# A change to a kernel

A Trainium2 kernel in raw Bass. Each change is traced through the code before it is run; then its result is given, and at the end why.

## The inputs

From the reference program:

~~~python
D_MODEL = 1024
BATCH = 1
SEQ = 1024
DEPTH = 1
DEC_BATCH = 1
DEC_SEQ = 256
PAST_LEN = 128
N_ATT_HEADS = 4
ATT_HEAD_DIM = 64
ATT_V_DIM = 2 * ATT_HEAD_DIM
ROT_DIM = ATT_HEAD_DIM // 4
ROPE_THETA = 500000.0
Q_BLOCK = 128
ATT_QK_W = N_ATT_HEADS * 2 * ATT_HEAD_DIM
ATT_V_W = N_ATT_HEADS * ATT_V_DIM
HY_WIDTH = 512
FILTER_EMB = 33
FILTER_HIDDEN = 64
DECAY_TARGET = 1e-2
FAST_DECAY_PCT = 0.3
SLOW_DECAY_PCT = 1.5
N_BRANCH = 2
IN_W = 2 * ATT_QK_W + ATT_V_W + 3 * HY_WIDTH + N_BRANCH * D_MODEL
N_MEM = 256
X_HEADS = 4
X_HEAD_DIM = D_MODEL // X_HEADS
N_EXPERTS = 16
EC_CAPACITY_FACTOR = 2
EXPERT_FF = 1024
EPS = 1e-6
kernel_name = "hybrid_diffattn_hyena_ec_encoder"
F32 = jnp.float32
~~~

The reference program's inputs, by name, type and shape:

~~~text
x_prompt: float32 [1, 1024, 1024]
x_sample: float32 [1, 256, 1024]
mem_prompt: float32 [1, 256, 1024]
mem_sample: float32 [1, 256, 1024]
norm_mix: float32 [1, 1024]
w_in: float32 [1, 1024, 5120]
lambda_q1: float32 [1, 64]
lambda_k1: float32 [1, 64]
lambda_q2: float32 [1, 64]
lambda_k2: float32 [1, 64]
subln: float32 [1, 128]
w_br_attn: float32 [1, 512, 1024]
hy_conv_w: float32 [1, 3, 1536]
hy_conv_b: float32 [1, 1536]
filt_w1: float32 [1, 33, 64]
filt_b1: float32 [1, 64]
filt_w2: float32 [1, 64, 64]
filt_b2: float32 [1, 64]
filt_w3: float32 [1, 64, 1024]
filt_freq: float32 [1, 64]
filt_bias: float32 [1, 512]
w_br_hyena: float32 [1, 512, 1024]
w_out: float32 [1, 1024, 1024]
norm_x: float32 [1, 1024]
norm_mem: float32 [1, 1024]
w_xq: float32 [1, 1024, 1024]
w_xkv: float32 [1, 1024, 2048]
w_xo: float32 [1, 1024, 1024]
norm_ffn: float32 [1, 1024]
w_router: float32 [1, 1024, 16]
w_exp_gate: float32 [1, 16, 1024, 1024]
w_exp_up: float32 [1, 16, 1024, 1024]
w_exp_down: float32 [1, 16, 1024, 1024]
norm_final: float32 [1024]
~~~

## The kernel

This version passes the check below. Parts that the changes do not touch are left out, as marked.

~~~python
from contextlib import ExitStack
import numpy as np
import concourse.bass as bass
from concourse import mybir
F32 = mybir.dt.float32
U32 = mybir.dt.uint32
BF16 = mybir.dt.bfloat16
ACT = mybir.ActivationFunctionType
ALU = mybir.AluOpType
AX = mybir.AxisListType
P = 128
D = 1024
KD = D // P
LP, LS = 1024, 256
T = LP + LS
NTP, NTS = LP // P, LS // P
NT = NTP + NTS
CHUNKS = [(0, 512), (512, 512), (1024, 256)]
HEADS, DH, DV = 4, 64, 128
ROT = DH // 4
HY = 512
HG = HY // P
EMB, FH = 33, 64
COL_K, COL_V, COL_HY = 512, 1024, 1536
COL_GA, COL_GB = 3072, 4096
NMEM = 256
XH, XD = 4, 256
NE, FF = 16, 1024
CP, CS = 2 * LP // NE, 2 * LS // NE
CE = CP + CS
EPS = 1e-6
LAM_INIT = 0.2
PI_LOW = 3.1415925
INV_2PI = float(np.float32(1 / (2 * np.pi)))
TWO_PI_A = 6.28125
TWO_PI_B = float(2 * np.pi - 6.28125)
ROUND = 12582912.0
V_MIX, V_X, V_MEM, V_FFN = 0, 8, 16, 24
V_CW, V_CB, V_FB, V_SUB, V_FREQ, V_B1, V_B2 = 32, 68, 80, 84, 85, 86, 87
NV = 88
def shape_tables():
    f = np.float32
    def order(n):
        return np.concatenate([np.arange(0, n, 2), np.arange(1, n, 2)])
# ... lines 45 to 65 left out
    def rows(m):
        kinds, n, w = m.shape
        return np.ascontiguousarray(m.reshape(kinds, n // P, P, w).transpose(2, 0, 1, 3).astype(f))
# ... lines 69 to 74 left out
    perm = np.zeros((P, P), f)
# ... lines 76 to 89 left out
    def __init__(self, eng, sem):
        self.eng, self.sem, self.base, self.n = eng, sem, 0, 0
    def inc(self, ins):
        ins.then_inc(self.sem, 1)
        self.n += 1
    def value(self):
        return self.base + self.n
    def wait(self):
        self.eng.wait_ge(self.sem, self.base + self.n)
    def enter(self, i, per):
        self.start, self.per = self.base + self.n, per
        self.base, self.n = i * per + (self.start - per), 0
    def leave(self, passes):
        assert self.n == self.per, (self.n, self.per)
        self.base, self.n = 0, self.start + passes * self.per
SEMS = """dve_step vec_zero vec_in vec_tr vec_ready const_in feat_in decay_in fwd_in inv_in
# ... lines 106 to 119 left out
def encoder_kernel(nc, a, out_p, out_s):
    def rows_of(p, s, t, n):
        return (p if t < n else s)[(t % n) * P:(t % n + 1) * P, :]
# ... lines 123 to 125 left out
    w_in = a["w_in"][0]
    acc = nc.dram_tensor("residual_rows", [T, D], F32, kind="Internal").ap()
    hn = nc.dram_tensor("normed_rows", [T, D], F32, kind="Internal").ap()
    acc_quarters = acc.rearrange("t (j n) -> (t j) n", j=4)
    with ExitStack() as ctx:
        sem = {n: ctx.enter_context(nc.semaphore(n)) for n in SEMS}
        arena = ctx.enter_context(nc.sbuf_tensor("arena", [P, 204 * 256], F32))
        PS = ctx.enter_context(nc.psum_tensor("banks", [P, 8, 512], F32))
        def at(kb, *dims):
            n = int(np.prod(dims))
            v = arena[:, int(kb * 256):int(kb * 256) + n]
            if len(dims) == 2:
                v = v.rearrange("p (a b) -> p a b", a=dims[0])
            if len(dims) == 3:
                v = v.rearrange("p (a b c) -> p a b c", a=dims[0], b=dims[1])
            return v
        def small(name, shape, dt=F32):
            return ctx.enter_context(nc.sbuf_tensor(name, shape, dt))
        vec, ident, perm = small("vec", [P, NV]), small("ident_sb", [P, P]), small("perm_sb", [P, P])
# ... lines 145 to 147 left out
        att = small("att", [P, 2, 4, 4])
        lam = small("lam", [P, 4])
# ... lines 150 to 156 left out
        UT = at(0, KD, T)
        SF, DF = at(0, NT, HY), at(20, NT, HY)
        DEC = at(60, NT, HY)
        KS = at(80, 5, 4, HY)
        TAP = at(80, 2, 2, HY)
        FWD, FWDS = at(120, 4, 4, 512), at(152, 4, P)
        FEAT, W3F, H1, H2 = at(154, T), at(159, 2 * HY), at(163, T), at(168, T)
        ARG, RND, W1F, W2F, VROW = at(173, T), at(178, T), at(183, P), at(183.5, P), at(184, P)
        HACC, HAB = at(186, 2, HY), at(192, 4, HY).rearrange("p (r s) c -> p r s c", r=2)
        XS = [at(182 + 4 * i, D) for i in range(3)]
        XN = [at(194 + 4 * i, D) for i in range(2)]
        SQJ = at(202, D // 2).bitcast(BF16)
        Z = at(40, HG, T)
        ZT = at(60, NT, HY)
        RAW, CX, CH = [at(166, LP + LS + 4), at(171.25, LP + LS + 4)], at(176.5, T), at(182, T)
        RAW0, CX0 = at(68, LP + LS + 4), at(73.25, T)
        HYW = [at(154 + 4 * i, KD, P) for i in range(3)] + [at(60, KD, P), at(64, KD, P)]
        TEF, TE, AB, TT = at(60, 2, HY), at(188, 2, HY), at(192, 4, HY), at(200, 2, HY)
        INV, INVS = at(154, 4, 4, 512), at(186, 4, P)
        V, AO, AT = at(80, NT, HY), at(60, NT, HY), at(100, HEADS, T)
        WV, COS, SIN = at(120, KD, HY), at(136, LP), at(140, LP)
        PP = [[at(120 + 8 * i + 4 * c, LP) for c in range(2)] for i in range(2)]
        WT = [at(144 + 4 * i, KD, P) for i in range(2)]
        WQ, WK = at(154, KD, P), at(158, KD, P)
        QRAW, KRAW, QT, K0, K1, RT = (at(162 + 5 * i, T) for i in range(6))
        LAMV = at(152, 4, DH)
        SQ = at(120, NT, HY)
        MT = at(60, KD, T)
        MGW = [(at(120 + 12 * b, KD, P), at(124 + 12 * b, KD, P), at(128 + 12 * b, HG, P), at(130 + 12 * b, HG, P))
               for b in range(2)]
        SG, TM = at(144, 2, 2, HY), at(152, 2, 2, HY)
        WO = at(160, KD, D)
        X = at(0, NT, D)
        U2T = at(100, KD, T)
        MEMT, MS = at(40, KD, 2 * NMEM), [at(56, D), at(96, D)]
        WXV, VM = at(60, KD, D), at(172, 4, D)
        XQW, XKW = [at(156 + 8 * b, KD, P) for b in range(2)], [at(160 + 8 * b, KD, P) for b in range(2)]
        QX, KX = at(60, KD, T), at(140, KD, 2 * NMEM)
        XP, PT = [at(156 + 4 * i, XH, NMEM) for i in range(2)], [at(164 + 4 * i, 2 * XH, P) for i in range(2)]
        OT = at(100, KD, T)
        WXO = [at(40, KD, 512), at(140, KD, 512)]
        HT = at(60, KD, T)
        LG, AF = at(156, NT, NE), at(157, T)[0:NE]
        VAL, IDX = at(162, CE)[0:NE], at(163, CE)[0:NE].bitcast(U32)
        SLOT_I, SLOT_V = at(164, P + CS + P)[0:NE], at(166, P + CS + P)[0:NE]
        RM = at(168, 2, 16)
        WG, WU, WD = [at(0, KD, 512), at(32, KD, 512)], [at(16, KD, 512), at(48, KD, 512)], [at(64, KD, 512), at(80, KD, 512)]
        XE, XES = at(100, D), at(104, D)[0:CS]
        XET, HE = at(112, KD, CE), at(117, KD, CE)
        SL = at(122, 2, CE)
        YP, YS = at(124, D), at(128, 256)
        GROW = at(130, D)
        FIN = [at(4 * t, D) for t in range(NT)]
        def blocked(dram, c0, n):
            return dram[:, bass.ds(c0, n)].rearrange("(k p) c -> p k c", p=P)
        def bank4(b):
            return PS[:, b, :].rearrange("p (a c) -> p a c", a=4)
        def wide(v, n):
            return v.unsqueeze(2).to_broadcast([v.shape[0], v.shape[1], n])
# ... lines 216 to 218 left out
        def taps_summed(r):
            return 2 * (r + 1) - 1 - (r >= NTP)
        def dft_read(q):
            return (4 * q if q < 5 else 20 + 20 * (q - 5)) + 4
        DFT_ALL = 20 + 5 * 20
        N_X, N_MEM, N_FFN = NT, 2 * NT, 2 * NT + 4
        NORMED = N_FFN + NT
        tiles = [slice(t * P, (t + 1) * P) for t in range(NT)]
        def keys(i):
            return (0, LP) if i < NTP else (LP, LS)
        def w_blocks(i):
            return (2 * i if i < NTP else 2 * NTP + (i - NTP)), (2 if i < NTP else 1)
        W_HEAD = 2 * NTP + NTS
        block = ctx.enter_context(nc.Block())
        @block.sync
        def _(sp):
# ... lines 235 to 243 left out
            sp.dma_start(ident[:, :], a["ident"]).then_inc(sem["const_in"], 16)
            sp.dma_start(perm[:, :], a["perm"]).then_inc(sem["const_in"], 16)
# ... lines 246 to 268 left out
            for g in range(HG):
# ... lines 270 to 273 left out
                if g >= 2:
                    sp.wait_ge(sem["hy_mm"], 3 * (2 * HG + g - 1))
                sp.dma_start(HYW[3 + g % 2], blocked(w_in, COL_HY + P * g, P)).then_inc(sem[f"hy_in_{g % 2}"], 16)
            sp.wait_ge(sem["inv_mm"], 3 * HG)
            sp.dma_start(WQ, blocked(w_in, 0, P)).then_inc(sem["wq_in"], 16)
            sp.dma_start(WK, blocked(w_in, COL_K, P)).then_inc(sem["wk_in"], 16)
            with sp.Fori(1, HEADS) as h:
                sp.wait_ge(sem["qk_mm"], h * 6)
                sp.dma_start(WQ, blocked(w_in, h * P, P)).then_inc(sem["wq_in"], 16)
                sp.dma_start(WK, blocked(w_in, h * P + COL_K, P)).then_inc(sem["wk_in"], 16)
            def merge_load(B, b):
                ga, gb, wa, wh = MGW[b]
                s = sem[f"mg_in_{b}"]
                sp.dma_start(ga, blocked(w_in, B * P + COL_GA, P)).then_inc(s, 16)
                sp.dma_start(gb, blocked(w_in, B * P + COL_GB, P)).then_inc(s, 16)
                sp.dma_start(wa, blocked(a["w_br_attn"][0], B * P, P)).then_inc(s, 16)
                sp.dma_start(wh, blocked(a["w_br_hyena"][0], B * P, P)).then_inc(s, 16)
            sp.wait_ge(sem["sub_ready"], 1)
            merge_load(0, 0)
            merge_load(1, 1)
            sp.dma_start(WO, blocked(a["w_out"][0], 0, D)).then_inc(sem["wo_in"], 16)
# ... lines 295 to 399 left out
        def _(pe):
            def product(out, pairs):
                for n, (l, r) in enumerate(pairs):
                    last = pe.matmul(out, l, r, start=(n == 0), stop=(n == len(pairs) - 1))
                return last
            def wait(name, v):
                pe.wait_ge(sem[name], v)
# ... lines 407 to 445 left out
            def turn_rows(q):
                wait("xn_ready", q + 1)
                for half in range(2):
                    if q >= 1:
                        wait("ut_ready", 2 * (q - 1) + half + 1)
                    for k in range(4):
                        last = pe.transpose(PS[:, 6 + half, k * P:(k + 1) * P], XN[q % 2][:, tiles[4 * half + k]], ident[:, :])
                    last.then_inc(sem["xn_tr"], 1)
# ... lines 454 to 505 left out
            wait("wv_in", 16)
            for t in range(NT):
                if t >= 2:
                    wait("v_ready", t - 1)
                product(PS[:, 6 + t % 2, :], [(UT[:, k, tiles[t]], WV[:, k, :]) for k in range(KD)]).then_inc(sem["v_mm"], 1)
            def head(h, first):
                wait("wq_in", h * 16 + 16)
                if first:
                    wait("raw_ready", 3 * HG)
                    wait("inv_used", HG)
                    wait("rope_in", 32)
                else:
                    wait("exp_ready", h * 20)
                for part, w in enumerate((WQ, WK)):
                    if part:
                        wait("wk_in", h * 16 + 16)
                        if not first:
                            wait("wt_ready", h * W_HEAD)
                    for n, (c0, cn) in enumerate(CHUNKS):
                        product(PS[:, 3 * part + n, 0:cn], [(w[:, k, :], UT[:, k, c0:c0 + cn]) for k in range(KD)]
                                ).then_inc(sem["qk_mm"], 1)
                for part, raw in enumerate((QRAW, KRAW)):
                    wait("raw_qk", h * 6 + (3 * part + 3))
                    for n, (c0, cn) in enumerate(CHUNKS):
                        product(PS[:, 3 * part + n, 0:cn], [(perm[:, :], raw[:, c0:c0 + cn])]).then_inc(sem["pm_mm"], 1)
                wait("q_roped", h + 1)
                wait("k_roped", h * 2 + 2)
                def scores(i):
                    k0, kn = keys(i)
                    for c, kk in enumerate((K0, K1)):
                        if i >= 1:
                            wait("exp_ready", h * 20 + (2 * i - 1 + c))
                        for n in range(0, kn, 512):
                            m = min(512, kn - n)
                            last = product(PS[:, 2 * c + n // 512, 0:m], [(QT[:, tiles[i]], kk[:, k0 + n:k0 + n + m])])
                        last.then_inc(sem["s_mm"], 1)
                def values(i):
                    k0, kn = keys(i)
                    before, groups = w_blocks(i)
                    wait("w_ready", h * NT + (i + 1))
                    for g in range(groups):
                        if i >= 1 or g >= 1:
                            prior = before + g if i > NTP or (i == NTP) else before + g - 1
                            if prior > 0:
                                wait("wt_ready", h * W_HEAD + prior)
                        for m in range(4 * g, min(4 * g + 4, kn // P)):
                            last = pe.transpose(PS[:, 4 + g, (m % 4) * P:(m % 4 + 1) * P], PP[i % 2][0][:, tiles[m]], ident[:, :])
                        last.then_inc(sem["w_tr"], 1)
                    if i >= 2:
                        wait("o_ready", h * NT + (i - 1))
                    wait("wt_ready", h * W_HEAD + (before + groups))
                    product(PS[:, 6 + i % 2, 0:P],
                            [(WT[i % 2][:, m, :], V[:, k0 // P + m, bass.ds(h * P, P)]) for m in range(kn // P)]
                            ).then_inc(sem["pv_mm"], 1)
                scores(0)
                for i in range(NT):
                    if i + 1 < NT:
                        scores(i + 1)
                    values(i)
            head(0, True)
            with pe.Fori(1, HEADS) as h:
                wait("o_ready", h * NT)
                head(h, False)
            wait("o_ready", HEADS * NT)
            wait("sub_ready", 1)
            for q in range(3 * HEADS):
                h, n = q // 3, q % 3
                if q >= 8:
                    wait("at_ready", q - 7)
                for t in range(4 * n, min(4 * n + 4, NT)):
                    last = pe.transpose(PS[:, q % 8, (t % 4) * P:(t % 4 + 1) * P], AO[:, t, tiles[h]], ident[:, :])
                last.then_inc(sem["sub_tr"], 1)
            wait("at_ready", 3 * HEADS)
            def merge(B, b, first):
                wait(f"mg_in_{b}", (B - b) * 32 + 64)
                ga, gb, wa, wh = MGW[b]
                for n, (c0, cn) in enumerate(CHUNKS):
                    s = 4 * ((b + n) % 2)
                    if not (first and 3 * b + n < 2):
                        wait("m_ready", B * 3 + (n - 1))
                    product(PS[:, s, 0:cn], [(ga[:, k, :], UT[:, k, c0:c0 + cn]) for k in range(KD)])
                    product(PS[:, s + 1, 0:cn], [(gb[:, k, :], UT[:, k, c0:c0 + cn]) for k in range(KD)])
                    product(PS[:, s + 2, 0:cn], [(wa[:, k, :], AT[:, k, c0:c0 + cn]) for k in range(HG)])
                    product(PS[:, s + 3, 0:cn], [(wh[:, k, :], Z[:, k, c0:c0 + cn]) for k in range(HG)]).then_inc(sem["mg_mm"], 1)
            wait("hz_ready", HG)
            merge(0, 0, True)
# ... lines 592 to 596 left out
            wait("wo_in", 16)
            for q in range(2 * NT):
# ... lines 599 to 601 left out
                product(PS[:, q % 6, :], [(MT[:, k, tiles[t]], WO[:, k, n * 512:(n + 1) * 512]) for k in range(KD)]
# ... lines 603 to 749 left out
        def _(act):
# ... lines 751 to 778 left out
            def raw_out(b, raw, first_bank):
                for n, off in enumerate((1, 513, LP + 3)):
                    cn = CHUNKS[n][1]
                    act.wait_ge(sem["hy_mm"], 3 * b + n + 1)
                    last = act.copy(raw[:, off:off + cn], PS[:, first_bank + n, 0:cn])
                last.then_inc(sem["raw_ready"], 1)
# ... lines 785 to 802 left out
            act.wait_ge(sem["lam_sum"], 2)
            act.activation(lam[:, 2:4], lam[:, 0:2], ACT.Exp).then_inc(sem["lam_exp"], 1)
            for t in range(NT):
                act.wait_ge(sem["v_mm"], t + 1)
                act.copy(V[:, t, :], PS[:, 6 + t % 2, :]).then_inc(sem["v_ready"], 1)
            def head(h, first):
                for part, raw in enumerate((QRAW, KRAW)):
                    if not first:
                        act.wait_ge(sem["k_roped"], h * 2)
                    for n, (c0, cn) in enumerate(CHUNKS):
                        act.wait_ge(sem["qk_mm"], h * 6 + (3 * part + n + 1))
                        act.copy(raw[:, c0:c0 + cn], PS[:, 3 * part + n, 0:cn]).then_inc(sem["raw_qk"], 1)
                def exps(i):
                    kn = keys(i)[1]
                    before, groups = w_blocks(i - 2) if i >= 2 else (0, 0)
                    for c in range(2):
                        act.wait_ge(sem["smax_ready"], h * 20 + (2 * i + c + 1))
                        if i >= 2:
                            act.wait_ge(sem["w_tr"], h * W_HEAD + (before + groups))
                        elif not first:
                            act.wait_ge(sem["w_tr"], h * W_HEAD)
                        s = PS[:, 2 * c:2 * c + 2, :].rearrange("p b n -> p (b n)")[:, 0:kn]
                        act.activation(PP[i % 2][c][:, 0:kn], s, ACT.Exp, bias=att[:, i % 2, 1, c:c + 1], scale=DH ** -0.5,
                                       accum_out=att[:, i % 2, 2, c:c + 1]).then_inc(sem["exp_ready"], 1)
                def maps(i):
                    before, groups = w_blocks(i)
                    kn = keys(i)[1]
                    for g in range(groups):
                        act.wait_ge(sem["w_tr"], h * W_HEAD + (before + g + 1))
                        if i >= 2:
                            act.wait_ge(sem["pv_mm"], h * NT + (i - 1))
                        elif not first:
                            act.wait_ge(sem["pv_mm"], h * NT)
                        m = min(4, kn // P - 4 * g)
                        act.copy(WT[i % 2][:, 4 * g:4 * g + m, :], bank4(4 + g)[:, 0:m, :]).then_inc(sem["wt_ready"], 1)
                exps(0)
                for i in range(NT):
                    if i + 1 < NT:
                        exps(i + 1)
                    maps(i)
            act.wait_ge(sem["lam_exp"], 1)
            head(0, True)
            with act.Fori(1, HEADS) as h:
                head(h, False)
            act.wait_ge(sem["sub_sum"], 1)
            act.activation(sub[:, 1, :], sub[:, 0, :], ACT.Sqrt, scale=1.0 / DV, bias=eps[:, 0:1]).then_inc(sem["sub_root"], 1)
            def gates_out(B, b, first):
                for n, (c0, cn) in enumerate(CHUNKS):
                    s = (b + n) % 2
                    act.wait_ge(sem["mg_mm"], B * 3 + (n + 1))
                    if not (first and 3 * b + n < 2):
                        act.wait_ge(sem["m_ready"], B * 3 + (n - 1))
                    for part in range(2):
                        act.activation(SG[:, s, part, 0:cn], PS[:, 4 * s + part, 0:cn], ACT.Sigmoid).then_inc(sem["mg_sig"], 1)
# ... lines 857 to 916 left out
        def _(dve):
# ... lines 918 to 1012 left out
                dve.wait_ge(sem["raw_ready"], b + 1)
# ... lines 1014 to 1061 left out
                            ins.then_inc(sem["inv_used"], 1)
                        else:
                            hz.inc(ins)
                dve.wait_ge(sem["inv_used"], g + 1)
# ... lines 1066 to 1074 left out
            dve.wait_ge(sem["lam_exp"], 1)
            c.inc(dve.tensor_tensor(lam[:, 0:1], lam[:, 3:4], lam[:, 2:3], ALU.subtract))
            c.wait()
            dve.tensor_scalar(lam[:, 0:1], lam[:, 0:1], -LAM_INIT, None, ALU.add).then_inc(sem["lam_ready"], 1)
            dve.wait_ge(sem["inv_mm"], 3 * HG)
            dve.memset(K0, 0.0).then_inc(sem["k_zero"], 1)
            dve.memset(K1, 0.0).then_inc(sem["k_zero"], 1)
            dve.wait_ge(sem["k_zero"], 2)
            dve.wait_ge(sem["lam_ready"], 1)
            dve.wait_ge(sem["rope_in"], 32)
            rope = smax = mix = step
            def head(h, first):
                for part, raw in enumerate((QRAW, KRAW)):
                    dve.wait_ge(sem["raw_qk"], h * 6 + (3 * part + 3))
                    for n, (c0, cn) in enumerate(CHUNKS):
                        dve.wait_ge(sem["pm_mm"], h * 6 + (3 * part + n + 1))
                        o = c0 % LP
                        to = QT if part == 0 else KRAW
                        if part == 1 and n == 0:
                            dve.wait_ge(sem["q_roped"], h + 1)
                        rope.inc(dve.tensor_tensor(RT[:, c0:c0 + cn], PS[:, 3 * part + n, 0:cn], SIN[:, o:o + cn], ALU.mult))
                        rope.inc(dve.tensor_tensor(to[:, c0:c0 + cn], raw[:, c0:c0 + cn], COS[:, o:o + cn], ALU.mult))
                    rope.wait()
                    if part == 0:
                        dve.tensor_tensor(QT, QT, RT, ALU.add).then_inc(sem["q_roped"], 1)
                    else:
                        dve.tensor_tensor(K0[0:DH, :], KRAW[0:DH, :], RT[0:DH, :], ALU.add).then_inc(sem["k_roped"], 1)
                        dve.tensor_tensor(K1[DH:P, :], KRAW[DH:P, :], RT[DH:P, :], ALU.add).then_inc(sem["k_roped"], 1)
                def maxima(i):
                    kn = keys(i)[1]
                    for c in range(2):
                        dve.wait_ge(sem["s_mm"], h * 20 + (2 * i + c + 1))
                        s = PS[:, 2 * c:2 * c + 2, :].rearrange("p b n -> p (b n)")[:, 0:kn]
                        smax.inc(dve.tensor_reduce(att[:, i % 2, 0, c:c + 1], s, AX.X, ALU.max))
                        smax.wait()
                        dve.tensor_scalar(att[:, i % 2, 1, c:c + 1], att[:, i % 2, 0, c:c + 1], -(DH ** -0.5), None,
                                          ALU.mult).then_inc(sem["smax_ready"], 1)
                def output(i):
                    dve.wait_ge(sem["pv_mm"], h * NT + (i + 1))
                    dve.tensor_scalar(AO[:, i, bass.ds(h * P, P)], PS[:, 6 + i % 2, 0:P], att[:, i % 2, 3, 0:1], None,
                                      ALU.mult).then_inc(sem["o_ready"], 1)
                def mixed(i):
                    kn = keys(i)[1]
                    dve.wait_ge(sem["exp_ready"], h * 20 + (2 * i + 2))
                    if i >= 2:
                        dve.wait_ge(sem["o_ready"], h * NT + (i - 1))
                    r = att[:, i % 2, :, :]
                    mix.inc(dve.reciprocal(r[:, 3, 0:2], r[:, 2, 0:2]))
                    mix.wait()
                    mix.inc(dve.tensor_scalar(r[:, 3, 2:3], r[:, 2, 0:1], r[:, 3, 1:2], lam[:, 0:1], ALU.mult, ALU.mult))
                    mix.wait()
                    dve.scalar_tensor_tensor(PP[i % 2][0][:, 0:kn], PP[i % 2][1][:, 0:kn], r[:, 3, 2:3], PP[i % 2][0][:, 0:kn],
                                             ALU.mult, ALU.add).then_inc(sem["w_ready"], 1)
                for i in range(NT):
                    maxima(i)
                    if i >= 2:
                        output(i - 2)
                    mixed(i)
                output(NT - 2)
                output(NT - 1)
                dve.wait_ge(sem["o_ready"], h * NT + NT)
            head(0, True)
            with dve.Fori(1, HEADS) as h:
                step.enter(h, 52)
                head(h, False)
            step.leave(HEADS - 1)
# ... lines 1141 to 1148 left out
            dve.tensor_tensor(heads, heads, wide(sub[:, 2, :], DV), ALU.mult).then_inc(sem["sub_ready"], 1)
            for q in range(3 * HEADS):
# ... lines 1151 to 1153 left out
                dve.tensor_scalar(AT[:, h, c0:c0 + cn], PS[:, q % 8, 0:cn], vec[:, V_SUB:V_SUB + 1], 1.0 - LAM_INIT,
                                  ALU.mult, ALU.mult).then_inc(sem["at_ready"], 1)
            mg = step
            def merged(B, b):
                for n, (c0, cn) in enumerate(CHUNKS):
                    s = (b + n) % 2
                    dve.wait_ge(sem["mg_sig"], B * 6 + (2 * n + 2))
                    for part in range(2):
                        mg.inc(dve.tensor_tensor(TM[:, s, part, 0:cn], SG[:, s, part, 0:cn], PS[:, 4 * s + 2 + part, 0:cn], ALU.mult))
                    mg.wait()
                    dve.tensor_tensor(MT[:, bass.ds(B, 1), c0:c0 + cn].rearrange("p a n -> p (a n)"), TM[:, s, 0, 0:cn], TM[:, s, 1, 0:cn],
                                      ALU.add).then_inc(sem["m_ready"], 1)
# ... lines 1166 to 1303 left out
_INS = ["x_prompt", "x_sample", "mem_prompt", "mem_sample", "norm_mix", "w_in", "lambda_q1", "lambda_k1",
# ... lines 1305 to 1307 left out
_OUTS = [(1, LP, D), (1, LS, D)]
def build(nc, arrays):
    a = {n: nc.dram_tensor(f"in_{n}", v.shape, F32, kind="ExternalInput").ap() for n, v in arrays.items()}
    outs = [nc.dram_tensor(f"out_{i}", s, F32, kind="ExternalOutput").ap() for i, s in enumerate(_OUTS)]
    encoder_kernel(nc, a, *outs)
# ... lines 1313 to 1321 left out
~~~

## The check

Each version is built for the chip and then run in the instruction-level simulator with its race detector on. The run must end, and the outputs must be finite and agree with the reference within bounds. A version can fail by a data race, a semaphore race, a deadlock, NaN or inf, wrong values, a read of memory that it has not written, or a refusal by the build. The simulator fills memory that was never written with NaN and refuses most reads of bytes that still belong to an earlier tile.

## Change 1, to the kernel above

~~~diff
--- before.py
+++ after.py
@@ -177,15 +177,16 @@
         WV, COS, SIN = at(120, KD, HY), at(136, LP), at(140, LP)
         PP = [[at(120 + 8 * i + 4 * c, LP) for c in range(2)] for i in range(2)]
         WT = [at(144 + 4 * i, KD, P) for i in range(2)]
-        WQ, WK = at(154, KD, P), at(158, KD, P)
-        QRAW, KRAW, QT, K0, K1, RT = (at(162 + 5 * i, T) for i in range(6))
+        WQ, WK = at(160, KD, P), at(164, KD, P)
+        QKRAW, RT = [at(168, T), at(173, T)], at(178, T)
+        QK = [[at(100 + 5 * i, T) for i in range(3)], [at(184 + 5 * i, T) for i in range(3)]]
         LAMV = at(152, 4, DH)
         SQ = at(120, NT, HY)
         MT = at(60, KD, T)
-        MGW = [(at(120 + 12 * b, KD, P), at(124 + 12 * b, KD, P), at(128 + 12 * b, HG, P), at(130 + 12 * b, HG, P))
+        MGW = [(at(160 + 12 * b, KD, P), at(164 + 12 * b, KD, P), at(168 + 12 * b, HG, P), at(170 + 12 * b, HG, P))
                for b in range(2)]
         SG, TM = at(144, 2, 2, HY), at(152, 2, 2, HY)
-        WO = at(160, KD, D)
+        WO = [at(120, KD, 512), at(184, KD, 512)]
         X = at(0, NT, D)
         U2T = at(100, KD, T)
         MEMT, MS = at(40, KD, 2 * NMEM), [at(56, D), at(96, D)]
@@ -229,6 +230,18 @@
         def w_blocks(i):
             return (2 * i if i < NTP else 2 * NTP + (i - NTP)), (2 if i < NTP else 1)
         W_HEAD = 2 * NTP + NTS
+        SUB_BANKS = (2, 3, 6, 7)
+        UNITS = HEADS * NT
+        def turned(u):
+            before, groups = w_blocks(u % NT)
+            return W_HEAD * (u // NT) + before, groups
+        RAW_JOBS = [[(0, 0)], [(1, 0)], [(0, 1)], [(1, 1)], [(0, 2), (1, 2)]]
+        TURN_JOBS = [[(0, 0)], [(1, 0)], [(1, 1)], [(0, 1)], [(0, 2), (1, 2)]]
+        def job_bank(h, j):
+            return 7 if h else j % 5
+        def roped(h, j):
+            done = [part for job in TURN_JOBS[:j] for part, _ in job]
+            return 3 * h + done.count(0), 6 * h + 2 * done.count(1)
         block = ctx.enter_context(nc.Block())
         @block.sync
         def _(sp):
@@ -275,12 +288,11 @@
                     sp.wait_ge(sem["hy_mm"], 3 * (2 * HG + g - 1))
                 sp.dma_start(HYW[3 + g % 2], blocked(w_in, COL_HY + P * g, P)).then_inc(sem[f"hy_in_{g % 2}"], 16)
             sp.wait_ge(sem["inv_mm"], 3 * HG)
-            sp.dma_start(WQ, blocked(w_in, 0, P)).then_inc(sem["wq_in"], 16)
-            sp.dma_start(WK, blocked(w_in, COL_K, P)).then_inc(sem["wk_in"], 16)
-            with sp.Fori(1, HEADS) as h:
-                sp.wait_ge(sem["qk_mm"], h * 6)
+            for h in range(HEADS):
+                if h:
+                    sp.wait_ge(sem["qk_mm"], 5 * h)
                 sp.dma_start(WQ, blocked(w_in, h * P, P)).then_inc(sem["wq_in"], 16)
-                sp.dma_start(WK, blocked(w_in, h * P + COL_K, P)).then_inc(sem["wk_in"], 16)
+                sp.dma_start(WK, blocked(w_in, COL_K + h * P, P)).then_inc(sem["wk_in"], 16)
             def merge_load(B, b):
                 ga, gb, wa, wh = MGW[b]
                 s = sem[f"mg_in_{b}"]
@@ -288,10 +300,14 @@
                 sp.dma_start(gb, blocked(w_in, B * P + COL_GB, P)).then_inc(s, 16)
                 sp.dma_start(wa, blocked(a["w_br_attn"][0], B * P, P)).then_inc(s, 16)
                 sp.dma_start(wh, blocked(a["w_br_hyena"][0], B * P, P)).then_inc(s, 16)
-            sp.wait_ge(sem["sub_ready"], 1)
+            sp.wait_ge(sem["q_roped"], 3 * HEADS)
+            sp.wait_ge(sem["k_roped"], 6 * HEADS)
             merge_load(0, 0)
             merge_load(1, 1)
-            sp.dma_start(WO, blocked(a["w_out"][0], 0, D)).then_inc(sem["wo_in"], 16)
+            sp.wait_ge(sem["s_mm"], 2 * UNITS)
+            sp.dma_start(WO[1], blocked(a["w_out"][0], 512, 512)).then_inc(sem["wo_in"], 16)
+            sp.wait_ge(sem["sub_ready"], 1)
+            sp.dma_start(WO[0], blocked(a["w_out"][0], 0, 512)).then_inc(sem["wo_in"], 16)
             with sp.Fori(1, KD // 2) as c:
                 for b in range(2):
                     sp.wait_ge(sem["mg_mm"], c * 6 + (3 * b - 3))
@@ -503,88 +519,117 @@
                     last = product(PS[:, 5, odd * P:(odd + 1) * P],
                                    [(KS[:, 4, 2 * odd + s, tiles[g]], INVS[:, 2 * odd + s, :]) for s in range(2)])
                 last.then_inc(sem["inv_mm"], 1)
+            def project_job(h, j):
+                if j == 0:
+                    wait("wq_in", 16 * (h + 1))
+                    wait("wk_in", 16 * (h + 1))
+                    if h == 0:
+                        wait("raw_ready", 3 * HG)
+                        wait("inv_used", HG)
+                if h and (h > 1 or j):
+                    if j:
+                        wait("raw_qk", 5 * h + j)
+                    else:
+                        wait("q_roped", 3 * h)
+                        wait("k_roped", 6 * h)
+                for n, (part, chunk) in enumerate(RAW_JOBS[j]):
+                    c0, cn = CHUNKS[chunk]
+                    last = product(PS[:, job_bank(h, j), n * cn:(n + 1) * cn],
+                                   [((WQ, WK)[part][:, k, :], UT[:, k, c0:c0 + cn]) for k in range(KD)])
+                last.then_inc(sem["qk_mm"], 1)
+            def turn_job(h, j):
+                wait("raw_qk", 5 * (h + 1))
+                if h and j:
+                    wait("q_roped", roped(h, j)[0])
+                    wait("k_roped", roped(h, j)[1])
+                for n, (part, chunk) in enumerate(TURN_JOBS[j]):
+                    c0, cn = CHUNKS[chunk]
+                    last = product(PS[:, job_bank(h, j), n * cn:(n + 1) * cn], [(perm[:, :], QKRAW[part][:, c0:c0 + cn])])
+                last.then_inc(sem["pm_mm"], 1)
+            def scores(u):
+                h, i = u // NT, u % NT
+                q, *both = QK[h % 2]
+                k0, kn = keys(i)
+                if i in (0, 4, NTP):
+                    ready = roped(h, {0: 3, 4: 4, NTP: 5}[i])
+                    wait("q_roped", ready[0])
+                    wait("k_roped", ready[1])
+                for c, kk in enumerate(both):
+                    if u >= 1:
+                        wait("exp_ready", 2 * (u - 1) + c + 1)
+                    for n in range(0, kn, 512):
+                        m = min(512, kn - n)
+                        last = product(PS[:, 2 * c + n // 512, 0:m], [(q[:, tiles[i]], kk[:, k0 + n:k0 + n + m])])
+                    last.then_inc(sem["s_mm"], 1)
+            def turn_map(u):
+                before, groups = turned(u)
+                wait("w_ready", u + 1)
+                for g in range(groups):
+                    if u >= 1:
+                        wait("wt_ready", turned(u - 1)[0] + min(g + 1, turned(u - 1)[1]))
+                    for m in range(4 * g, min(4 * g + 4, keys(u % NT)[1] // P)):
+                        last = pe.transpose(PS[:, 4 + g, (m % 4) * P:(m % 4 + 1) * P], PP[u % 2][0][:, tiles[m]], ident[:, :])
+                    last.then_inc(sem["w_tr"], 1)
+            def values(u):
+                h, i = u // NT, u % NT
+                k0, kn = keys(i)
+                before, groups = turned(u)
+                if u >= 4:
+                    wait("o_ready", u - 3)
+                wait("wt_ready", before + groups)
+                product(PS[:, 6, (u % 4) * P:(u % 4 + 1) * P],
+                        [(WT[u % 2][:, m, :], V[:, k0 // P + m, tiles[h]]) for m in range(kn // P)]).then_inc(sem["pv_mm"], 1)
+            for j in range(5):
+                project_job(0, j)
             wait("wv_in", 16)
             for t in range(NT):
                 if t >= 2:
                     wait("v_ready", t - 1)
                 product(PS[:, 6 + t % 2, :], [(UT[:, k, tiles[t]], WV[:, k, :]) for k in range(KD)]).then_inc(sem["v_mm"], 1)
-            def head(h, first):
-                wait("wq_in", h * 16 + 16)
-                if first:
-                    wait("raw_ready", 3 * HG)
-                    wait("inv_used", HG)
-                    wait("rope_in", 32)
-                else:
-                    wait("exp_ready", h * 20)
-                for part, w in enumerate((WQ, WK)):
-                    if part:
-                        wait("wk_in", h * 16 + 16)
-                        if not first:
-                            wait("wt_ready", h * W_HEAD)
-                    for n, (c0, cn) in enumerate(CHUNKS):
-                        product(PS[:, 3 * part + n, 0:cn], [(w[:, k, :], UT[:, k, c0:c0 + cn]) for k in range(KD)]
-                                ).then_inc(sem["qk_mm"], 1)
-                for part, raw in enumerate((QRAW, KRAW)):
-                    wait("raw_qk", h * 6 + (3 * part + 3))
-                    for n, (c0, cn) in enumerate(CHUNKS):
-                        product(PS[:, 3 * part + n, 0:cn], [(perm[:, :], raw[:, c0:c0 + cn])]).then_inc(sem["pm_mm"], 1)
-                wait("q_roped", h + 1)
-                wait("k_roped", h * 2 + 2)
-                def scores(i):
-                    k0, kn = keys(i)
-                    for c, kk in enumerate((K0, K1)):
-                        if i >= 1:
-                            wait("exp_ready", h * 20 + (2 * i - 1 + c))
-                        for n in range(0, kn, 512):
-                            m = min(512, kn - n)
-                            last = product(PS[:, 2 * c + n // 512, 0:m], [(QT[:, tiles[i]], kk[:, k0 + n:k0 + n + m])])
-                        last.then_inc(sem["s_mm"], 1)
-                def values(i):
-                    k0, kn = keys(i)
-                    before, groups = w_blocks(i)
-                    wait("w_ready", h * NT + (i + 1))
-                    for g in range(groups):
-                        if i >= 1 or g >= 1:
-                            prior = before + g if i > NTP or (i == NTP) else before + g - 1
-                            if prior > 0:
-                                wait("wt_ready", h * W_HEAD + prior)
-                        for m in range(4 * g, min(4 * g + 4, kn // P)):
-                            last = pe.transpose(PS[:, 4 + g, (m % 4) * P:(m % 4 + 1) * P], PP[i % 2][0][:, tiles[m]], ident[:, :])
-                        last.then_inc(sem["w_tr"], 1)
-                    if i >= 2:
-                        wait("o_ready", h * NT + (i - 1))
-                    wait("wt_ready", h * W_HEAD + (before + groups))
-                    product(PS[:, 6 + i % 2, 0:P],
-                            [(WT[i % 2][:, m, :], V[:, k0 // P + m, bass.ds(h * P, P)]) for m in range(kn // P)]
-                            ).then_inc(sem["pv_mm"], 1)
-                scores(0)
-                for i in range(NT):
-                    if i + 1 < NT:
-                        scores(i + 1)
-                    values(i)
-            head(0, True)
-            with pe.Fori(1, HEADS) as h:
-                wait("o_ready", h * NT)
-                head(h, False)
-            wait("o_ready", HEADS * NT)
+            for j in range(5):
+                turn_job(0, j)
+            wait("q_roped", 3)
+            wait("k_roped", 6)
+            wait("v_ready", NT)
+            scores(0)
+            for u in range(UNITS):
+                if u + 1 < UNITS:
+                    scores(u + 1)
+                if u >= 1:
+                    values(u - 1)
+                turn_map(u)
+                h, i = u // NT + 1, u % NT
+                if h < HEADS:
+                    project_job(h, i) if i < 5 else turn_job(h, i - 5)
+            values(UNITS - 1)
+            def merge_gates(b, n):
+                s, (c0, cn) = 4 * ((b + n) % 2), CHUNKS[n]
+                for part in range(2):
+                    product(PS[:, s + part, 0:cn], [(MGW[b][part][:, k, :], UT[:, k, c0:c0 + cn]) for k in range(KD)])
+            wait("mg_in_0", 64)
+            wait("exp_ready", 2 * UNITS)
+            merge_gates(0, 0)
+            wait("wt_ready", W_HEAD * HEADS)
+            merge_gates(0, 1)
+            wait("o_ready", UNITS)
             wait("sub_ready", 1)
             for q in range(3 * HEADS):
                 h, n = q // 3, q % 3
-                if q >= 8:
-                    wait("at_ready", q - 7)
+                if q >= 4:
+                    wait("at_ready", q - 3)
                 for t in range(4 * n, min(4 * n + 4, NT)):
-                    last = pe.transpose(PS[:, q % 8, (t % 4) * P:(t % 4 + 1) * P], AO[:, t, tiles[h]], ident[:, :])
+                    last = pe.transpose(PS[:, SUB_BANKS[q % 4], (t % 4) * P:(t % 4 + 1) * P], AO[:, t, tiles[h]], ident[:, :])
                 last.then_inc(sem["sub_tr"], 1)
             wait("at_ready", 3 * HEADS)
             def merge(B, b, first):
                 wait(f"mg_in_{b}", (B - b) * 32 + 64)
-                ga, gb, wa, wh = MGW[b]
+                wa, wh = MGW[b][2:]
                 for n, (c0, cn) in enumerate(CHUNKS):
                     s = 4 * ((b + n) % 2)
                     if not (first and 3 * b + n < 2):
                         wait("m_ready", B * 3 + (n - 1))
-                    product(PS[:, s, 0:cn], [(ga[:, k, :], UT[:, k, c0:c0 + cn]) for k in range(KD)])
-                    product(PS[:, s + 1, 0:cn], [(gb[:, k, :], UT[:, k, c0:c0 + cn]) for k in range(KD)])
+                    if not (first and 3 * b + n < 2):
+                        merge_gates(b, n)
                     product(PS[:, s + 2, 0:cn], [(wa[:, k, :], AT[:, k, c0:c0 + cn]) for k in range(HG)])
                     product(PS[:, s + 3, 0:cn], [(wh[:, k, :], Z[:, k, c0:c0 + cn]) for k in range(HG)]).then_inc(sem["mg_mm"], 1)
             wait("hz_ready", HG)
@@ -594,12 +639,12 @@
                 for b in range(2):
                     merge(c * 2 + b, b, False)
             wait("m_ready", 3 * KD)
-            wait("wo_in", 16)
+            wait("wo_in", 32)
             for q in range(2 * NT):
                 t, n = q // 2, q % 2
                 if q >= 6:
                     wait("x1_ready", q - 5)
-                product(PS[:, q % 6, :], [(MT[:, k, tiles[t]], WO[:, k, n * 512:(n + 1) * 512]) for k in range(KD)]
+                product(PS[:, q % 6, :], [(MT[:, k, tiles[t]], WO[n][:, k, :]) for k in range(KD)]
                         ).then_inc(sem["wo_mm"], 1)
             for t in range(NT):
                 turn_rows(N_X + t)
@@ -802,48 +847,44 @@
                 raw_out(2 * HG + g, RAW0, 0)
             act.wait_ge(sem["lam_sum"], 2)
             act.activation(lam[:, 2:4], lam[:, 0:2], ACT.Exp).then_inc(sem["lam_exp"], 1)
+            def raw_out_job(h, j):
+                act.wait_ge(sem["qk_mm"], 5 * h + j + 1)
+                if h and j == 0:
+                    act.wait_ge(sem["q_roped"], 3 * h)
+                    act.wait_ge(sem["k_roped"], 6 * h)
+                for n, (part, chunk) in enumerate(RAW_JOBS[j]):
+                    c0, cn = CHUNKS[chunk]
+                    last = act.copy(QKRAW[part][:, c0:c0 + cn], PS[:, job_bank(h, j), n * cn:(n + 1) * cn])
+                last.then_inc(sem["raw_qk"], 1)
+            def exps(u):
+                kn = keys(u % NT)[1]
+                for c in range(2):
+                    act.wait_ge(sem["smax_ready"], 2 * u + c + 1)
+                    if u >= 2:
+                        act.wait_ge(sem["w_tr"], sum(turned(u - 2)))
+                    s = PS[:, 2 * c:2 * c + 2, :].rearrange("p b n -> p (b n)")[:, 0:kn]
+                    act.activation(PP[u % 2][c][:, 0:kn], s, ACT.Exp, bias=att[:, u % 2, 1, c:c + 1], scale=DH ** -0.5,
+                                   accum_out=att[:, u % 2, 2, c:c + 1]).then_inc(sem["exp_ready"], 1)
+            def maps(u):
+                before, groups = turned(u)
+                for g in range(groups):
+                    act.wait_ge(sem["w_tr"], before + g + 1)
+                    if u >= 2:
+                        act.wait_ge(sem["pv_mm"], u - 1)
+                    m = min(4, keys(u % NT)[1] // P - 4 * g)
+                    act.copy(WT[u % 2][:, 4 * g:4 * g + m, :], bank4(4 + g)[:, 0:m, :]).then_inc(sem["wt_ready"], 1)
+            for j in range(5):
+                raw_out_job(0, j)
             for t in range(NT):
                 act.wait_ge(sem["v_mm"], t + 1)
                 act.copy(V[:, t, :], PS[:, 6 + t % 2, :]).then_inc(sem["v_ready"], 1)
-            def head(h, first):
-                for part, raw in enumerate((QRAW, KRAW)):
-                    if not first:
-                        act.wait_ge(sem["k_roped"], h * 2)
-                    for n, (c0, cn) in enumerate(CHUNKS):
-                        act.wait_ge(sem["qk_mm"], h * 6 + (3 * part + n + 1))
-                        act.copy(raw[:, c0:c0 + cn], PS[:, 3 * part + n, 0:cn]).then_inc(sem["raw_qk"], 1)
-                def exps(i):
-                    kn = keys(i)[1]
-                    before, groups = w_blocks(i - 2) if i >= 2 else (0, 0)
-                    for c in range(2):
-                        act.wait_ge(sem["smax_ready"], h * 20 + (2 * i + c + 1))
-                        if i >= 2:
-                            act.wait_ge(sem["w_tr"], h * W_HEAD + (before + groups))
-                        elif not first:
-                            act.wait_ge(sem["w_tr"], h * W_HEAD)
-                        s = PS[:, 2 * c:2 * c + 2, :].rearrange("p b n -> p (b n)")[:, 0:kn]
-                        act.activation(PP[i % 2][c][:, 0:kn], s, ACT.Exp, bias=att[:, i % 2, 1, c:c + 1], scale=DH ** -0.5,
-                                       accum_out=att[:, i % 2, 2, c:c + 1]).then_inc(sem["exp_ready"], 1)
-                def maps(i):
-                    before, groups = w_blocks(i)
-                    kn = keys(i)[1]
-                    for g in range(groups):
-                        act.wait_ge(sem["w_tr"], h * W_HEAD + (before + g + 1))
-                        if i >= 2:
-                            act.wait_ge(sem["pv_mm"], h * NT + (i - 1))
-                        elif not first:
-                            act.wait_ge(sem["pv_mm"], h * NT)
-                        m = min(4, kn // P - 4 * g)
-                        act.copy(WT[i % 2][:, 4 * g:4 * g + m, :], bank4(4 + g)[:, 0:m, :]).then_inc(sem["wt_ready"], 1)
-                exps(0)
-                for i in range(NT):
-                    if i + 1 < NT:
-                        exps(i + 1)
-                    maps(i)
-            act.wait_ge(sem["lam_exp"], 1)
-            head(0, True)
-            with act.Fori(1, HEADS) as h:
-                head(h, False)
+            exps(0)
+            for u in range(UNITS):
+                if u + 1 < UNITS:
+                    exps(u + 1)
+                maps(u)
+                if u // NT + 1 < HEADS and u % NT < 5:
+                    raw_out_job(u // NT + 1, u % NT)
             act.wait_ge(sem["sub_sum"], 1)
             act.activation(sub[:, 1, :], sub[:, 0, :], ACT.Sqrt, scale=1.0 / DV, bias=eps[:, 0:1]).then_inc(sem["sub_root"], 1)
             def gates_out(B, b, first):
@@ -1077,67 +1118,70 @@
             c.wait()
             dve.tensor_scalar(lam[:, 0:1], lam[:, 0:1], -LAM_INIT, None, ALU.add).then_inc(sem["lam_ready"], 1)
             dve.wait_ge(sem["inv_mm"], 3 * HG)
-            dve.memset(K0, 0.0).then_inc(sem["k_zero"], 1)
-            dve.memset(K1, 0.0).then_inc(sem["k_zero"], 1)
-            dve.wait_ge(sem["k_zero"], 2)
+            for _, k0, k1 in QK:
+                dve.memset(k0, 0.0).then_inc(sem["k_zero"], 1)
+                dve.memset(k1, 0.0).then_inc(sem["k_zero"], 1)
+            dve.wait_ge(sem["k_zero"], 4)
             dve.wait_ge(sem["lam_ready"], 1)
             dve.wait_ge(sem["rope_in"], 32)
-            rope = smax = mix = step
-            def head(h, first):
-                for part, raw in enumerate((QRAW, KRAW)):
-                    dve.wait_ge(sem["raw_qk"], h * 6 + (3 * part + 3))
-                    for n, (c0, cn) in enumerate(CHUNKS):
-                        dve.wait_ge(sem["pm_mm"], h * 6 + (3 * part + n + 1))
-                        o = c0 % LP
-                        to = QT if part == 0 else KRAW
-                        if part == 1 and n == 0:
-                            dve.wait_ge(sem["q_roped"], h + 1)
-                        rope.inc(dve.tensor_tensor(RT[:, c0:c0 + cn], PS[:, 3 * part + n, 0:cn], SIN[:, o:o + cn], ALU.mult))
-                        rope.inc(dve.tensor_tensor(to[:, c0:c0 + cn], raw[:, c0:c0 + cn], COS[:, o:o + cn], ALU.mult))
-                    rope.wait()
+            def rotate(h, j):
+                q, k0, k1 = QK[h % 2]
+                dve.wait_ge(sem["pm_mm"], 5 * h + j + 1)
+                for n, (part, chunk) in enumerate(TURN_JOBS[j]):
+                    if h or j or n:
+                        dve.wait_ge(sem["q_roped"], roped(h, j)[0] + n)
+                        if h or j > 1 or n:
+                            dve.wait_ge(sem["k_roped"], roped(h, j)[1])
+                    c0, cn = CHUNKS[chunk]
+                    cols, o = slice(c0, c0 + cn), c0 % LP
+                    raw = QKRAW[part][:, cols]
+                    step.inc(dve.tensor_tensor(RT[:, cols], PS[:, job_bank(h, j), n * cn:(n + 1) * cn], SIN[:, o:o + cn], ALU.mult))
+                    step.inc(dve.tensor_tensor(raw, raw, COS[:, o:o + cn], ALU.mult))
+                    step.wait()
                     if part == 0:
-                        dve.tensor_tensor(QT, QT, RT, ALU.add).then_inc(sem["q_roped"], 1)
+                        dve.tensor_tensor(q[:, cols], raw, RT[:, cols], ALU.add).then_inc(sem["q_roped"], 1)
                     else:
-                        dve.tensor_tensor(K0[0:DH, :], KRAW[0:DH, :], RT[0:DH, :], ALU.add).then_inc(sem["k_roped"], 1)
-                        dve.tensor_tensor(K1[DH:P, :], KRAW[DH:P, :], RT[DH:P, :], ALU.add).then_inc(sem["k_roped"], 1)
-                def maxima(i):
-                    kn = keys(i)[1]
-                    for c in range(2):
-                        dve.wait_ge(sem["s_mm"], h * 20 + (2 * i + c + 1))
-                        s = PS[:, 2 * c:2 * c + 2, :].rearrange("p b n -> p (b n)")[:, 0:kn]
-                        smax.inc(dve.tensor_reduce(att[:, i % 2, 0, c:c + 1], s, AX.X, ALU.max))
-                        smax.wait()
-                        dve.tensor_scalar(att[:, i % 2, 1, c:c + 1], att[:, i % 2, 0, c:c + 1], -(DH ** -0.5), None,
-                                          ALU.mult).then_inc(sem["smax_ready"], 1)
-                def output(i):
-                    dve.wait_ge(sem["pv_mm"], h * NT + (i + 1))
-                    dve.tensor_scalar(AO[:, i, bass.ds(h * P, P)], PS[:, 6 + i % 2, 0:P], att[:, i % 2, 3, 0:1], None,
-                                      ALU.mult).then_inc(sem["o_ready"], 1)
-                def mixed(i):
-                    kn = keys(i)[1]
-                    dve.wait_ge(sem["exp_ready"], h * 20 + (2 * i + 2))
-                    if i >= 2:
-                        dve.wait_ge(sem["o_ready"], h * NT + (i - 1))
-                    r = att[:, i % 2, :, :]
-                    mix.inc(dve.reciprocal(r[:, 3, 0:2], r[:, 2, 0:2]))
-                    mix.wait()
-                    mix.inc(dve.tensor_scalar(r[:, 3, 2:3], r[:, 2, 0:1], r[:, 3, 1:2], lam[:, 0:1], ALU.mult, ALU.mult))
-                    mix.wait()
-                    dve.scalar_tensor_tensor(PP[i % 2][0][:, 0:kn], PP[i % 2][1][:, 0:kn], r[:, 3, 2:3], PP[i % 2][0][:, 0:kn],
-                                             ALU.mult, ALU.add).then_inc(sem["w_ready"], 1)
-                for i in range(NT):
-                    maxima(i)
-                    if i >= 2:
-                        output(i - 2)
-                    mixed(i)
-                output(NT - 2)
-                output(NT - 1)
-                dve.wait_ge(sem["o_ready"], h * NT + NT)
-            head(0, True)
-            with dve.Fori(1, HEADS) as h:
-                step.enter(h, 52)
-                head(h, False)
-            step.leave(HEADS - 1)
+                        dve.tensor_tensor(k0[0:DH, cols], raw[0:DH, :], RT[0:DH, cols], ALU.add).then_inc(sem["k_roped"], 1)
+                        dve.tensor_tensor(k1[DH:P, cols], raw[DH:P, :], RT[DH:P, cols], ALU.add).then_inc(sem["k_roped"], 1)
+            def maxima(u):
+                kn = keys(u % NT)[1]
+                for c in range(2):
+                    dve.wait_ge(sem["s_mm"], 2 * u + c + 1)
+                    s = PS[:, 2 * c:2 * c + 2, :].rearrange("p b n -> p (b n)")[:, 0:kn]
+                    step.inc(dve.tensor_reduce(att[:, u % 2, 0, c:c + 1], s, AX.X, ALU.max))
+                    step.wait()
+                    dve.tensor_scalar(att[:, u % 2, 1, c:c + 1], att[:, u % 2, 0, c:c + 1], -(DH ** -0.5), None,
+                                      ALU.mult).then_inc(sem["smax_ready"], 1)
+            def output(u):
+                h, i = u // NT, u % NT
+                dve.wait_ge(sem["pv_mm"], u + 1)
+                dve.tensor_scalar(AO[:, i, tiles[h]], PS[:, 6, (u % 4) * P:(u % 4 + 1) * P], att[:, u % 2, 3, 0:1], None,
+                                  ALU.mult).then_inc(sem["o_ready"], 1)
+            def mixed(u):
+                kn = keys(u % NT)[1]
+                dve.wait_ge(sem["exp_ready"], 2 * u + 2)
+                if u >= 2:
+                    dve.wait_ge(sem["o_ready"], u - 1)
+                r = att[:, u % 2, :, :]
+                step.inc(dve.reciprocal(r[:, 3, 0:2], r[:, 2, 0:2]))
+                step.wait()
+                step.inc(dve.tensor_scalar(r[:, 3, 2:3], r[:, 2, 0:1], r[:, 3, 1:2], lam[:, 0:1], ALU.mult, ALU.mult))
+                step.wait()
+                dve.scalar_tensor_tensor(PP[u % 2][0][:, 0:kn], PP[u % 2][1][:, 0:kn], r[:, 3, 2:3], PP[u % 2][0][:, 0:kn],
+                                         ALU.mult, ALU.add).then_inc(sem["w_ready"], 1)
+            for j in range(5):
+                rotate(0, j)
+            for u in range(UNITS):
+                maxima(u)
+                h, i = (u - 1) // NT + 1, (u - 1) % NT
+                if u >= 1 and h < HEADS and i >= 5:
+                    rotate(h, i - 5)
+                if u >= 2:
+                    output(u - 2)
+                mixed(u)
+            output(UNITS - 2)
+            output(UNITS - 1)
+            dve.wait_ge(sem["o_ready"], UNITS)
             c = step
             heads = AO.rearrange("p t (h v) -> p (t h) v", h=HEADS)
             c.inc(dve.tensor_tensor(SQ, AO, AO, ALU.mult))
@@ -1151,7 +1195,7 @@
                 h, n = q // 3, q % 3
                 c0, cn = CHUNKS[n]
                 dve.wait_ge(sem["sub_tr"], q + 1)
-                dve.tensor_scalar(AT[:, h, c0:c0 + cn], PS[:, q % 8, 0:cn], vec[:, V_SUB:V_SUB + 1], 1.0 - LAM_INIT,
+                dve.tensor_scalar(AT[:, h, c0:c0 + cn], PS[:, SUB_BANKS[q % 4], 0:cn], vec[:, V_SUB:V_SUB + 1], 1.0 - LAM_INIT,
                                   ALU.mult, ALU.mult).then_inc(sem["at_ready"], 1)
             mg = step
             def merged(B, b):
~~~

### Trace

1. The diff, hunk by hunk.
- Layout: WQ 160–164 KiB, WK 164–168, QKRAW 168–178, RT 178–183. QK[0] is at 100–115 and QK[1] at 184–199. MGW moves to 160–184; WO splits into 120–136 and 184–200.
- Helpers: `UNITS` = 40, `turned`, job lists, `job_bank`, `roped`, `SUB_BANKS`.
- sync: WQ/WK loads unrolled; merge loads gated on `q_roped` 12 and `k_roped` 24; WO halves gated on `s_mm` 80 and on `sub_ready`.
- PE: heads become one stream of units. Projection and rotation jobs use bank 7, values use four column slots of bank 6, and two gate products are hoisted.
- WO product: `wo_in` 32 and `WO[n]`.
- ACT and DVE: matching streams; `lam_exp` wait on ACT removed; four `k_zero` memsets; subnorm banks 2, 3, 6, 7.

2. Space. KS spans 80–120 and INV 154–186. Do the new buffers clobber them? The memsets follow `dve.wait_ge(sem["inv_mm"], 3 * HG)`, and the WQ/WK loads have the same wait. QKRAW is filled after PE's projection, which follows the last inverse in PE order. The QK[1] rows 189–199 lie over AB and TE, whose transform lines are left out; the last inverse products come after the KS that those produce. No printed conflict appears.

3. Merge weights over 160–184. `q_roped` reaches 3 per head and `k_roped` 6, so 12 and 24 mean that every rotation has finished. Each rotation follows `pm_mm`, so PE's reads of WQ, WK and QKRAW are over too. WO[1] over QK[1] waits for `s_mm` 80, the last scores. WO[0] over PP and SQ waits for `sub_ready`. These close. WO[1] also covers XN at 194–202, which the old WO (160–192) did not; the writer of XN after the x1 sums is left out, so that stays undecided.

4. DMA counts. WQ for head 1 waits for `qk_mm` 5, and PE has by then taken `wq_in` 16, so one WQ load is in flight at a time. The two WO loads share `wo_in`, and PE waits for the whole 32, not for an intermediate 16. Mixed completions cannot satisfy it early.

5. Rotation on DVE. `roped(0, j)` for j = 0..5 gives (0,0), (1,0), (1,2), (1,4), (2,4), (3,6). Job 1 reuses RT chunk 0 after `q_roped` 1; job 3 reuses chunk 1 after `k_roped` 4; job 4's second part waits for `q_roped` 3. The products are followed by `step.wait()`. The K1 operands all start at partition 64. The in-place product on QKRAW follows the job's `pm_mm`, hence PE's read. Ordered.

6. Readiness of scores. Unit 0 waits for q 1, k 4: query chunk 0 and key chunks 0 and 1. Unit 4 takes (2,4), unit 8 takes (3,6); the next heads add 3 and 6. Head h overwrites QK[h%2] only after a `maxima` well past head h-2's last scores. These are right.

7. Deadlock at a head boundary. `turn_job(1,0)` is at PE u=5; `rotate(1,0)` runs on DVE at u=6 after `maxima(6)`, whose scores PE issued at u=5. `scores(10)` at PE u=9 needs (4,10), which `rotate(1,2)` at DVE u=8 supplies from the turn job of u=7. `project_job(2,0)` at PE u=10 needs (6,12), reached by `rotate(1,4)` on DVE at u=10, whose `pm_mm` 10 comes from PE u=9. At the end, u=30 is the last rotation. No cycle.

8. PP, WT and banks 4–5. `exps(u)` waits for `w_tr` through unit u-2; `maps(u)` waits for `pv_mm` u-1. At u=10, `turned(9)` is (17,1), so both groups wait for `wt_ready` 18. At u=8 the wait is 15, covering bank 4 of unit 7. All exact.

9. Bank 7. Projection j waits for the copy of j-1 through `raw_qk` 5h+j; a turn job waits for all five copies, then for each previous rotation. Head 1's first job is covered by `v_ready` 10. One engine at a time.

10. Bank 6. The write is `product(PS[:, 6, (u % 4) * P:(u % 4 + 1) * P]`, guarded by `if u >= 4: wait("o_ready", u - 3)`. The read is in `output`: `PS[:, 6, (u % 4) * P:(u % 4 + 1) * P]`, guarded by `pv_mm` u+1. For u=8, `values(8)` writes columns 0–127 after `o_ready` 5, i.e. after `output(4)`. The bytes of units 5, 6 and 7 differ from it, but the bank and the partitions are the same. Is `output(7)` ordered against `values(8)`?

11. Other chains into `values(8)` at PE u=9: `scores(10)` needs `exp_ready` through unit 9, hence `maxima(9)`; `wt_ready` of unit 8 needs `mixed(8)`. DVE runs `mixed(8)`, then at u=9 `maxima(9)`, `rotate(1,3)`, `output(7)`. So `output(6)` is covered, being before `mixed(8)`; `output(7)` comes after both known points. In the other direction `output(7)` waits only for `pv_mm` 8, which is `values(7)`. Also `scores(10)` wants `q_roped` 4 and `k_roped` 10, not job 3. Neither order is enforced.

12. Can they meet in time? At u=9 `rotate(1,3)` puts two products and one add of 512 fp32 columns between `maxima(9)` and `output(7)`. Meanwhile ACT does `exps(9)` and the copy of `maps(8)`, then PE starts `values(8)`. The two are close together. The Trainium skill says that in its PSUM page a TensorE write and a VectorE read of one bank × quadrant collide even at disjoint columns, with no arbitration. The removed code alternated `6 + i % 2`, so adjacent units used separate banks and `o_ready` i-1 guarded the reuse. The four-slot form keeps bytes apart but lets neighbours share a bank.

13. Tail. Hoisted gates use banks 0–1 after `exp_ready` 80 and banks 4–5 after `wt_ready` 72. Subnorm banks 2, 3, 6, 7 follow `o_ready` 40, and reuse waits for `at_ready` q-3. AT over QK[0] follows all scores. The removed ACT wait on `lam_exp` is harmless, since DVE, the reader, still waits for it.

14. Weighing. Buffers, counts and the boundary schedule hold on the printed lines. The one open fault is bank 6: `values(u)` against `output(u-1)` with no order, a PSUM bank conflict under the check's first kind of race. It depends on the detector working by bank rather than by byte; the XN overlap is a lesser, unseen risk. The forecast is a data race.

Verdict before the run: it fails with a data race (chance of passing: 42 in 100).

### Result

The version failed with a data race.

~~~text
PsumBankConflict: PSUM bank conflict (core 0): PE WRITE(banks) and the earlier DVE READ(banks) both use PSUM bank 6, partitions 0-31, and nothing orders them: the earlier instruction is DVE instruction #384 and engine PE is only synchronized with DVE instructions through #383.
Prior Instruction I-7086 : DVE TensorScalarPtr wait:S[pv_mm]>=1 out=[dt.float32@arena_set+15360:[[52224, 128], [1, 128]]] in=[dt.float32@banks_set+3072:[[4096, 128], [1, 128]], dt.float32@att_set+12:[[32, 128], [1, 1]]] op0=AluOpType.mult reverse0=False op1=AluOpType.bypass reverse1=False apply_transpose=False is_tensor_scalar_addr=False is_scalar_tensor_tensor=False is_tensor_tensor_scan=False negate_second_output=False  update:S[o_ready]++1
Current Instruction I-1490 :  PE Matmult wait:S[wt_ready]>=4 out=[dt.float32@banks_set+3200:[[4096, 128], [1, 128]]] in=[dt.float32@arena_set+20480:[[52224, 128], [1, 128]], dt.float32@arena_set+37888:[[52224, 128], [1, 128]]] start_tensor_calc=True stop_tensor_calc=False tile_size=(128, 128) tile_position=(0, 0) 
~~~

## Trying a fix

Steps 10 to 12 found this fault. The earlier DVE read, `pv_mm`>=1 at banks+3072, is `output(0)` in slot 0 of bank 6; the PE write at banks+3200, `wt_ready`>=4, is `values(1)` in slot 1. The guard must wait for `output(u-1)`; bank 7 is taken.

~~~diff
--- before.py
+++ after.py
@@ -575,6 +575,6 @@
                 k0, kn = keys(i)
                 before, groups = turned(u)
-                if u >= 4:
-                    wait("o_ready", u - 3)
+                if u >= 1:
+                    wait("o_ready", u)
                 wait("wt_ready", before + groups)
                 product(PS[:, 6, (u % 4) * P:(u % 4 + 1) * P],
~~~

With `o_ready` u, `values(u)` follows `output(u-1)`, and `pv_mm` u+1 orders the other direction, so bank 6 has one user at a time. No cycle appears: `output(u-1)` needs `values(u-1)`, plus scores and a turn job that PE issues an iteration earlier; `values(39)` follows `output(38)` likewise. The remaining risk is what the first message hid, chiefly WO[1] over XN at 194 to 200 KiB, whose writer is left out. A pass is somewhat more likely than not. Chance of passing: 66 in 100.

The patched version passed the check.

The run confirms that waiting for `output(u-1)` orders bank 6, and that no second fault stops the check; the patched version was not run on a chip. The patch cures the fault. It gives up the overlap of `values(u)` with `output(u-1)`, and with any rotation that DVE runs before that output. The forecast's XN risk rested on a left-out writer, and no fault appeared there.

## Why change 1 failed

The deciding rule is in the Trainium skill's PSUM page: two engines may not touch one bank × 32-partition quadrant unordered, even at different columns. Before the change, `6 + i % 2` gave neighbouring units different banks, and reuse waited for the output two units back. On a chip, by the same page, an overlap raises `PSUM_COLLISION` and mostly corrupts the read; not run there.

The trace in hindsight. The forecast was right and by the real cause. Steps 10 and 11 decided it. The traced pair, u=8, is a later case; in the first, at u=1, the `u >= 4` guard gives no wait at all.

Step 1 is false in "Projection and rotation jobs use bank 7": `job_bank` gives head 0 banks 0 to 4. Its "two gate products are hoisted" miscounts: two `merge_gates` calls are hoisted, and each makes two products, so four. Step 3 is false in "also covers XN at 194–202": WO[1] ends at 200, so the overlap is 194–200.

The result settles step 14's doubt whether the detector works by bank. Step 3's XN question rested on left-out lines; the patched version keeps that layout and passes. Step 12's "close together" was a guess about timing.

To carry over. When a change packs outputs that had alternated between PSUM banks into column slots of one bank, check that each TensorE write is ordered, one way or the other, with every access by another engine to the same quadrants of that bank, not only with the accesses to its own slot.
